# A change to a kernel

A Trainium2 kernel in raw Bass. Each change is traced through the code before it is run; then its result is given, and at the end why.

## The inputs

From the reference program:

~~~python
D_MODEL = 1024
BATCH = 1
SEQ = 512
DEPTH = 2
GRID_W = 64
CTX_LEN = 256
N_MIXERS = 2
NORM_EPS = 1e-6
DN_QK_HEADS = 8
DN_V_HEADS = 16
DN_HEAD_K = 128
DN_HEAD_V = 128
DN_KEY_DIM = DN_QK_HEADS * DN_HEAD_K
DN_VAL_DIM = DN_V_HEADS * DN_HEAD_V
DN_CONV_DIM = 2 * DN_KEY_DIM + DN_VAL_DIM
DN_CONV_K = 5
DN_CHUNK = 64
DN_IN_DIM = DN_CONV_DIM + DN_VAL_DIM + 4 * DN_V_HEADS
DT_MIN = 0.001
DT_MAX = 0.1
ATT_Q_HEADS = 8
ATT_KV_HEADS = 2
ATT_HEAD_DIM = 128
ATT_Q_DIM = ATT_Q_HEADS * ATT_HEAD_DIM
ATT_KV_DIM = ATT_KV_HEADS * ATT_HEAD_DIM
ATT_IN_DIM = ATT_Q_DIM + 2 * ATT_KV_DIM + ATT_Q_DIM
ATT_BLOCK = 128
ROPE_THETA = 10000.0
N_DN_LAYERS = (DEPTH + N_MIXERS - 1) // N_MIXERS
N_ATT_LAYERS = DEPTH // N_MIXERS
F32 = jnp.float32
DEPTH_2 = 1
N_MEM = 256
MAX_POS_OFFSET = 1024
BLOCK = 128
RMS_EPS = 1e-6
NEG_INF = -1e30
MLA_HEADS = 8
MLA_NOPE = 64
MLA_ROPE = 32
MLA_V = 64
MLA_QK_DIM = MLA_NOPE + MLA_ROPE
MLA_Q_RANK = 384
MLA_KV_RANK = 256
DIL_GROUPS = 3
def setup_inputs(seed=0):
    out = dict(first_inputs(seed))
    for name, value in second_inputs(seed + 1).items():
        if name != "x":
            out[name + "_2"] = value
    return out
def setup_inputs(seed=0):
    import zlib
    import numpy as np
    out = dict(_drawn_inputs(seed))
    spreads = {}
    factors = {'norm_g': 6.398,
     'dn_o_norm_g': 8.0,
     'att_q_norm_g': 8.0,
     'att_k_norm_g': 8.0,
     'mla_q_norm_2': 3.714,
     'g_mem_2': 3.301,
     'conv_b_2': 6.98}
    for name, (base, spread) in spreads.items():
        noise = np.random.default_rng([zlib.crc32(name.encode()), seed]).standard_normal(out[name].shape)
        drawn = base * np.exp(spread * noise) if base else spread * noise
        out[name] = __import__('jax').numpy.asarray(drawn.astype(out[name].dtype))
    for name, factor in factors.items():
        out[name] = (out[name] * factor).astype(out[name].dtype)
    return out
~~~

## The kernel

This version passes the check below. Parts that the changes do not touch are left out, as marked.

~~~python
import itertools
import math
from contextlib import ExitStack
import numpy as np
import concourse.bass as bass
from concourse import mybir
F32 = mybir.dt.float32
I32 = mybir.dt.int32
ALU = mybir.AluOpType
ACT = mybir.ActivationFunctionType
AX = mybir.AxisListType.X
MUL, ADD, SUB, MAX = ALU.mult, ALU.add, ALU.subtract, ALU.max
LN_SET = "natural_log_exp_and_others"
T_ALL, T_CTX, T_LAT = 768, 256, 512
# ... lines 15 to 28 left out
class Signals:
    def __init__(self, new_sem):
        self.new_sem, self.sems, self.counts, self.events = new_sem, {}, {}, {}
        self.engine, self.dry = None, True
    def of(self, engine):
        self.engine = engine
# ... lines 35 to 45 left out
    def mark(self, name, *which):
        return self.count((name, *which), self.engine + "_" + STAGE.get(name.split("_")[0], name.split("_")[0]), 1)
    def landed(self, name, *which):
        return self.count((name, *which), name, 16)
    def at(self, name, *which):
        if self.dry:
            return None, 0
        sem, value = self.events[(name, *which)]
        return self.sems[sem], value
class Issued:
    def then_inc(self, sem, by):
        return self
# ... lines 58 to 65 left out
    def wait_ge(self, sem, value):
        pass
# ... lines 68 to 70 left out
    def wait_ge(self, sem, value):
        if self.met.get(id(sem), 0) < value:
            self.met[id(sem)] = value
            self.e.wait_ge(sem, value)
# ... lines 75 to 97 left out
def bc(ap, axis, shape):
    return ap.unsqueeze(axis).to_broadcast(shape)
# ... lines 100 to 176 left out
SEVEN = ("P1", "P2", "P6", "P5", "P7", "P3", "P4")
def dn_order():
    def project(j):
        return [("proj", j, n, part) for n in range(4) for part in range(4)]
    def conv(j, n, first=0, last=5):
        return [("conv", j, n, q) for q in range(first, last)]
    def unit(j, p, name):
        return [("pair", j, p, name, part) for part in range(2)]
# ... lines 185 to 193 stand in the diff
    yield from p[6:8]
    yield "ab", 0
    yield from conv(0, 1)
    yield from p[8:10]
    yield "ab", 1
    yield "silu", 0, 0, 1
    yield "norm_sq", 0, 0
    yield p[10]
    yield "ab", 2
    yield "norm", 0, 0
    yield p[11]
# ... lines 205 to 210 stand in the diff
    yield "kn", 0
# ... lines 212 to 222 stand in the diff
        def z_add(name):
# ... lines 224 to 237 stand in the diff
            if j:
                yield "zg", j - 1
            yield "silu", j, 2, 3
            yield from unit(k, 0, "P3")
            yield "solve", j, 1
            yield "pair_add", k, 0, "P3"
            yield from unit(k, 0, "P4")
# ... lines 245 to 248 left out
            yield from unit(k, 1, "P1") + unit(k, 1, "P2") + unit(k, 1, "P6")
            for i in range(9, 16):
                yield "solve", j, i
            yield from unit(k, 1, "P5")
            yield "solved", j
            yield "pair_add", k, 1, "P2"
            if j:
# ... lines 256 to 271 stand in the diff
                      [("norm_x", k, 0), ("norm", k, 1)] + zh[10:12],
                      z_add("P3") + zh[12:] + [("norm_x", k, 1)], []]
            if j == 0:
                behind = [[x for x in more if x not in z and x != ("pair_add", 0, 2, "P2")] for more in behind]
            if k == 7:
                behind[7] = [("silu", 7, 2, 3)]
        else:
            p = [("mod_k", n, x) for n in (4, 5) for x in range(8)][1:] + zh
            out = [("out", 0, k, (0, 1)) for k in DN_OUT[:14]]
            behind = [*(out[a:a + 2] for a in range(0, 14, 2)), []]
            behind[2] += [("zg", 7)]
# ... lines 283 to 288 stand in the diff
                yield "solve", 7, i
                yield from p[3 + i:4 + i] if i < 6 else p[2 * i - 3:2 * i - 1] if i < 13 else []
# ... lines 291 to 295 left out
                if i == 14:
                    yield "pair_add", 7, 2, "P2"
            yield "solved", 7
            yield "fin_y", 6
            yield "pair_add", 7, 2, "P5"
            yield from p[23:25]
            yield "pair_add", 7, 2, "P7"
            yield from p[25:27]
            yield "pair_add", 7, 2, "P3"
            yield from p[27:]
        for (what, size), more in zip(JOINS, behind):
            for g in range(3):
                yield what, size, j, g
# ... lines 309 to 319 stand in the diff
            for s in range(6):
                within[s] = [out.pop(0)]
            for s in (1, 3):
                after[s] = [out.pop(0)]
        for s in range(6):
            yield "scan_s", j, s, 0
            yield "scan_s", j, s, 1
            yield from scale[s][:1]
            yield "scan_v", j, s, 0
            yield "scan_v", j, s, 1
            yield from scale[s][1:2]
            yield from within[s]
# ... lines 332 to 334 left out
            yield from scale[s][2:]
# ... lines 336 to 338 left out
            if (j, s) == (6, 0):
# ... lines 340 to 355 stand in the diff
        yield "osq", j
# ... lines 357 to 367 left out
    at, live, free, pending = 0, [], list(range(lanes)), []
# ... lines 369 to 385 left out
        while pending and not any(row is x for x in live for row in pending[0][1]):
# ... lines 387 to 395 left out
def gqa_order():
# ... lines 397 to 399 left out
    for i, s in enumerate(own):
# ... lines 401 to 403 left out
        if s[0] == "weights":
            row += 1
            now = min(len(beside), len(beside) * (i + 1) // till)
            if done < 16 <= now:
                yield from beside[done:16]
                yield "att_silu", 0
                silu, done, now = row, 16, max(now, 19)
            yield from beside[done:now]
            if now == len(beside) > done:
                yield "att_silu", 1
                silu = row
# ... lines 415 to 420 left out
def program(nc, D):
    ctx = ExitStack()
    with ctx:
        S = Signals(lambda name: ctx.enter_context(nc.semaphore(name)))
        at, mark, landed = S.at, S.mark, S.landed
        WORDS = 57232
        arena = ctx.enter_context(nc.sbuf_tensor("arena", [128, WORDS], F32))
        ps = ctx.enter_context(nc.psum_tensor("ps", [128, 8, 512], F32))
# ... lines 429 to 436 left out
        def K(name, a=0, b=None):
            lo, hi = CONST[name]
            return cst[:, lo + a:hi if b is None else lo + b]
# ... lines 440 to 442 left out
        ident, ones, eps = K("ident"), K("ones"), K("eps")
# ... lines 444 to 460 left out
        gt, beta, eg, neg_eg, bkdec, gl = (take(192) for _ in range(6))
# ... lines 462 to 464 left out
        o_ms, nbeta = take(12), take(192)
        at_Yf = top[0]
        Yf, PT, AT, Sst = take(6 * 512), take(6 * 512), take(6 * 512), take(512)
        at_XL = top[0]
        rr, vn, vd, qs = (take(512) for _ in range(4))
# ... lines 470 to 473 left out
        sqA, rsA = take(T_ALL), take(T_ALL)
# ... lines 475 to 648 left out
        def cols(x, c, d, h0, n=2):
            a = c * 32 + d * 16 + h0
            return x[:, a:a + n]
# ... lines 652 to 666 left out
            return x.rearrange("p (l m f) -> p m f l", m=4, f=4)
        def grouped(x, g):
# ... lines 669 to 675 stand in the diff
        def place(c, d, h):
            return c * 512 + h * 256 + d * 128
# ... lines 678 to 697 left out
                return [x[:, m * T_PAD:(m + 1) * T_PAD] for m in range(2)]
            return [raw_of(j, 2 * p + m)[:, 2:772] for m in range(2)]
# ... lines 700 to 706 stand in the diff
            return (0, 1, 7) if (j, p) == (7, 2) else PAIR_BANKS[p]
        PAIRS = [(1, 0)]
# ... lines 709 to 712 left out
        def partners(size, d):
            a = (size // 32) * 64 + d * 32
            return bc(K("join", a, a + 32).rearrange("p (b t) -> p b t", t=size), 1, [128, 4, 32 // size, size])
# ... lines 716 to 726 left out
        ROWS = slice(0, 96)
        SCAN = list(zip([0, 1, 2, 3, 4, 5], [1, 0, 5, 4, 3, 2]))
# ... lines 729 to 810 left out
        def sync_program(e):
# ... lines 812 to 817 left out
            for n in range(1, 4):
                e.dma_start(ada0[n], D["ada_w"][n]).then_inc(*landed(f"in_ada{n}", 0))
            held = {}
            def fetch(i):
# ... lines 822 to 830 left out
                if name == "br" and n:
                    e.wait_ge(*at("branch_pe", n - 1, 3))
                    e.dma_start(ring[s][:, 0:2048], parts[0]).then_inc(*landed("br_half", n))
                    e.wait_ge(*at("branch_pe", n - 1, 7))
                    a, parts = 2048, parts[1:]
                for p, part in enumerate(parts):
                    last = p == len(parts) - 1
                    e.dma_start(ring[s][:, a:a + part.shape[1]], part).then_inc(
                        *landed(f"ring{s}", name, n, *([] if last else [p])))
                    a += part.shape[1]
                held[s] = name, n
            def blocks_in(j):
                e.wait_ge(*at("blocks_out", j, 1, 6 if j else 7))
                if j:
                    e.wait_ge(*at("blocks_side", j, 7))
# ... lines 846 to 851 stand in the diff
                        *landed("inverses_out", j, n))
# ... lines 853 to 855 left out
                e.wait_ge(*at("inv_act", j, "turned"))
# ... lines 857 to 868 left out
            for i in range(ahead + 1):
                if i == ahead:
                    e.wait_ge(*at("mu0_u", 7))
                    for q, size in enumerate((16, 32)):
                        for n in range(3):
                            e.dma_start(joined[size][n], D["join"][q]).then_inc(*landed(f"in_joins{size}", n))
                fetch(i)
            for what, *which in dn_order():
                if what == "turn" and which == [7, 1]:
                    e.wait_ge(*at("v", 7, 1))
                    e.dma_start(ada_g, D["ada_w"][4]).then_inc(*landed("in_ada0", 1))
# ... lines 880 to 884 left out
                    fetch(ahead)
# ... lines 886 to 891 stand in the diff
                    for q in range(8):
                        block_out(e, which[0], 0, 2, q).then_inc(*landed("blocks_out", which[0], 0, q))
                elif what == "blocks":
                    for c in range(2, 6):
                        e.wait_ge(*at("inv_dve", which[0], c, "AT"))
                    for q in range(0, 8, 2 if which[0] else 1):
                        block_out(e, which[0], 2, 6, q).then_inc(*landed("blocks_out", which[0], 1, q))
                    blocks_in(*which)
                    if which[0] == 7:
                        e.wait_ge(*at("inv_dve", 7, 5, "PT"))
                        result_in(3, 4, [arena[:, at_sqA:at_sqA + 2 * T_ALL]])
                elif what == "mod_k" and which == [4, 7]:
                    e.wait_ge(*at("mod_pe", 4))
                    result_in(0, 3, [arena[:, mark_raw:mark_raw + 6 * T_ALL]])
                elif what == "mod_k" and which == [5, 7]:
# ... lines 907 to 910 left out
                elif what == "x" and which[:3] == [32, 7, 0]:
                    fetch(DELTA + 1)
                    e.wait_ge(*at("inv_pe", 7, 2, "y", 16))
                    result_in(5, 6, [arena[:, at_joined:at_joined + 2 * T_ALL]])
                    h, x = (y.rearrange("p (k n) -> p k n", k=8) for y in (hT, D["xT"]))
                    e.dma_start(h[:, :, 256:768], x[:, :, 258:770]).then_inc(*landed("in_h", 0))
                    e.dma_start(h[:, :, 0:256], x[:, :, 0:256]).then_inc(*landed("in_h", 1))
                elif what == "solved":
# ... lines 919 to 921 left out
                    for q in range(8):
                        back_turned(e, which[0], q).then_inc(*landed("back_turned", which[0], q))
                    for q in range(0, 8, 2):
                        back(e, which[0], q).then_inc(*landed("back", which[0], q))
            e.wait_ge(*at("scan_o_pe", 7, 5))
            for n in range(3):
                if n == 2:
                    e.wait_ge(*at("fin_pe", 7))
                e.dma_start(ada1[n], D["ada_w"][6 + n]).then_inc(*landed(f"in_ada{n}", 2))
# ... lines 931 to 945 left out
        def tensor_program(e):
            S.of("pe")
            emptied = {b: None for b in range(8)}
            def take_banks(*banks):
                for b in banks:
                    if emptied[b]:
                        e.wait_ge(*at(*emptied[b]))
            def leave_banks(event, *banks):
                for b in banks:
                    emptied[b] = event
# ... lines 956 to 964 left out
            def mod_k(n, k):
# ... lines 966 to 1038 left out
            def ab(step):
                if step == 0:
                    w = slab("ab", 0)
                    e.wait_ge(*here("ab", 0))
# ... lines 1043 to 1049 left out
                    m.then_inc(*mark("ab_pe", "in"))
                    leave_banks(("ab_lg",), 4)
                elif step == 2:
                    e.wait_ge(*at("ab_g"))
                    take_banks(4, 5)
                    for d in range(2):
                        e.matmul(ps[:, 5, d * 96:d * 96 + 96].rearrange("p (c h) -> p c h", c=6),
                                 K("tri", d * 128, d * 128 + 128), gv[:, d], start=True, stop=True)
# ... lines 1058 to 1064 stand in the diff
                if part == 0:
                    e.wait_ge(*here("dn", j))
# ... lines 1067 to 1109 left out
            def turn(j, h):
                e.wait_ge(*at("silu", j, 2 + h))
                b, x = 0 if j == 7 else 2, conv_of(j, 2 + h)
                take_banks(b, b + 1)
                for c in range(6):
                    a = c * 128 + (4 if c >= 2 else 2)
                    m = e.transpose(ps[:, b + c // 4, (c % 4) * 128:(c % 4) * 128 + 128], x[:, a:a + 128], ident)
                m.then_inc(*mark("turn_pe", j, h))
                leave_banks(("v", j, h), b, b + 1)
            def kn(j):
                e.wait_ge(*at("qk", j, 1))
                take_banks(0, 1)
                for c in range(6):
                    m = e.transpose(ps[:, c // 4, (c % 4) * 128:(c % 4) * 128 + 128],
# ... lines 1124 to 1142 stand in the diff
                e.matmul(ps[:, b, 0:128], kc, kc, start=True, stop=True)
                e.matmul(ps[:, b, 128:256], kc, qc, start=True, stop=True).then_inc(*mark("inv_pe", j, c, "KK"))
                leave_banks(("inv_dve", j, c, "QK"), b)
            def turner(U):
                return cst[U, CONST["ident"][0] + U.start:CONST["ident"][0] + U.stop]
            def join_x(j, g):
                b = JOIN_BANKS[g]
                e.wait_ge(*at("inv_act", j, g, "y", 16))
# ... lines 1151 to 1154 left out
                m.then_inc(*mark("inv_pe", j, g, "x", 32))
                leave_banks(("inv_dve", j, g, "x", 32), b)
            def join_p(size, j, g):
# ... lines 1158 to 1160 left out
                else:
                    e.wait_ge(*at("inv_dve", j, g, "x", 32))
# ... lines 1163 to 1291 left out
            for what, *which in dn_order():
# ... lines 1293 to 1296 left out
                elif what == "ab":
                    ab(*which)
                elif what == "mod_k":
                    mod_k(*which)
# ... lines 1301 to 1305 left out
                    turn(*which)
                elif what == "kn":
# ... lines 1308 to 1315 stand in the diff
                    halves_x(*which[1:]) if which[0] == 64 else join_x(*which[1:])
                elif what == "p":
# ... lines 1318 to 1383 left out
            def rows(tag, what, lane, h, q, P, width, b, scores):
# ... lines 1385 to 1398 left out
            for what, *which in gqa_order():
# ... lines 1400 to 1422 left out
                elif what in ("scores", "weights", "turn_p"):
                    lane, h, q = which
# ... lines 1425 to 1539 left out
            for what, *which in lane_order(8, dilated(0)):
# ... lines 1541 to 1555 left out
                else:
                    lane, h, q = which
# ... lines 1558 to 1594 left out
            for g in range(3):
# ... lines 1596 to 1600 left out
                for what, *which in lane_order(4, dilated(g + 1) if g < 2 else memory()):
# ... lines 1602 to 1621 left out
                    else:
                        lane, h, q = which
# ... lines 1624 to 1650 left out
            for what, *which in after_mix:
# ... lines 1652 to 1657 left out
                elif what == "pv":
                    h, = which
                    P = PT_mem[h % 2].rearrange("p (c q) -> p c q", c=2)
# ... lines 1661 to 1669 left out
                elif what in ("scores", "weights", "turn_p"):
                    lane, h, q = which
# ... lines 1672 to 1743 left out
        def scalar_program(e):
            S.of("act")
            def copy(out, x, scale=None):
                if scale is None:
                    return e.activation(out, x, ACT.Copy)
                return e.activation(out, x, ACT.Copy, scale=scale)
# ... lines 1750 to 1784 left out
            e.activation(rstd0, rstd0, ACT.Exp, scale=-0.5).then_inc(*mark("mu0_r", 1))
            for n in (0, 2, 3):
                e.wait_ge(*at("mod_pe", n))
                copy(row[0:2, n * 512:(n + 1) * 512], ps[0:2, n % 2, :]).then_inc(*mark("mod_row", n))
            e.wait_ge(*at("mu0_u", 7))
            e.dma_start(dtb, D["dt_bias"].partition_broadcast(128)).then_inc(*landed("in_dtb"))
            e.dma_start(expa, D["a_log"].partition_broadcast(128)).then_inc(*landed("in_alog"))
            lgv = lg.rearrange("p (c a x) -> p c a x", c=6, a=2)
            tv = tmp.rearrange("p (c x) -> p c x", c=6)
            def dch(x):
                return x.rearrange("p (c d h) -> p d c h", c=6, d=2)
            def ab(step):
                if step == 0:
                    e.wait_ge(*at("ab_pe", "in"))
                    copy(lg, ps[:, 4, 0:384]).then_inc(*mark("ab_lg"))
                    e.wait_ge(*at("ab_lg"))
                    e.activation(tv, lgv[:, :, 0, :], ACT.Exp, scale=-1.0).then_inc(*mark("ab_eb"))
                    e.wait_ge(*at("in_alog"))
                    e.activation(expa, expa, ACT.Exp).then_inc(*mark("ab_ea"))
                elif step == 1:
# ... lines 1805 to 1807 left out
                    e.activation(tm2, tm2, ACT.Exp, scale=-1.0).then_inc(*mark("ab_sp", 1))
                    e.wait_ge(*at("ab_sp", 1))
# ... lines 1810 to 1821 stand in the diff
                e.wait_ge(*at("pads"))
                b1, b2 = PROJ0[n]
                copy(r[:, 260:772], ps[:, b1, :])
                copy(r[:, 2:258], ps[:, b2, 0:256]).then_inc(*mark("raw", j, n))
            def pair_snap(j, p, name):
                if name not in ("P1", "P6", "P7", "P4"):
                    return
# ... lines 1829 to 1836 stand in the diff
                elif j == 7:
                    e.wait_ge(*at("scan_yr", 6, 0, 1))
# ... lines 1839 to 1841 left out
                copy(pair_half(j, p, place_), ps[:, pair_banks(j, p, name)[0], 0:HALF_PAD]).then_inc(*mark(f"pair_{event}", j, p))
            def silu(j, *tiles):
                if j >= 2:
                    e.wait_ge(*at("scan_o_pe", j - 2, 5))
                for n in tiles or range(4):
# ... lines 1847 to 1851 left out
                    e.wait_ge(*at("conv", j, n))
                    e.activation(o1, c[:, 2:258], ACT.Silu)
                    e.activation(o2, c[:, 260:772], ACT.Silu).then_inc(*mark("silu", j, n))
                e.preload_act_table_set(LN_SET)
            def norm(j, n):
                e.wait_ge(*at("nrm_pe", j, n))
                if n:
                    e.wait_ge(*at("qk", j, 0))
                elif j:
                    e.wait_ge(*at("qk", j - 1, 1))
                b = 6 if j else 0
                e.activation(rsA, psf[:, b * 512:b * 512 + T_ALL], ACT.Ln, bias=eps).then_inc(*mark("nrm_ln", j, n))
                e.wait_ge(*at("nrm_ln", j, n))
                if n == 0:
                    m = e.activation(rsA, rsA, ACT.Exp, scale=-0.5, bias=K("lnq"))
                else:
                    m = e.activation(rsA, rsA, ACT.Exp, scale=-0.5)
                m.then_inc(*mark("nrm_r", j, n))
            def kn(j):
                e.wait_ge(*at("kn_pe", j))
                copy(kN[j % 2], psf[:, 0:T_ALL]).then_inc(*mark("kn", j))
            def zg(j):
                for event in ("c11", "c12", "c21", "c22"):
                    e.wait_ge(*at(f"pair_{event}", j, 2))
                e.activation(zg_of(j), zg_of(j), ACT.Silu).then_inc(*mark("z_silu", j))
# ... lines 1877 to 1902 stand in the diff
            def blocks(j):
                e.wait_ge(*at("blocks_in1", j))
                copy(Ab[ROWS, 256:512].rearrange("p (a b) -> p a b", b=16), turned(Ab[ROWS, 512:768])).then_inc(
                    *mark("inv_act", j, "blocks"))
            def solved(j):
                e.wait_ge(*at("solved", j))
                copy(Ab[ROWS, 512:768].rearrange("p (a b) -> p a b", b=16), turned(XT[ROWS, 0:256]))
                copy(XT[ROWS, 512:768].rearrange("p (a b) -> p a b", b=16), turned(XT[ROWS, 256:512])).then_inc(
                    *mark("inv_act", j, "turned"))
            def join_y(size, j, g):
                e.wait_ge(*at("inv_pe", j, g, "y", size))
# ... lines 1914 to 1919 left out
                m.then_inc(*mark("inv_act", j, g, "y", size))
            def halves_y(j, g):
                e.wait_ge(*at("inv_pe", j, g, "y", 64))
# ... lines 1923 to 1926 left out
                m.then_inc(*mark("inv_act", j, g, "y", 64))
# ... lines 1928 to 1930 left out
            def scan_s(j, s, d):
# ... lines 1932 to 1936 left out
                for h in range(2):
                    m = copy(un(qs, 2 * d + h), ps[:, 5 + 2 * d, h * 128:h * 128 + 128],
                             scale=cols(eg, SCAN[s][d], d, 2 * j + h, 1))
                m.then_inc(*mark("scan_qs", j, s, d))
            def scan_v(j, s, d):
# ... lines 1942 to 1944 left out
                for h in range(2):
                    m = copy(un(vn, 2 * d + h), ps[:, 4 + 2 * d, h * 128:h * 128 + 128],
                             scale=cols(beta, SCAN[s][d], d, 2 * j + h, 1))
# ... lines 1948 to 2057 left out
            def rows(tag, what, lane, h, q, P, small, width, b, es, out, freed, biased=False, den=None, nm=None):
# ... lines 2059 to 2070 left out
            for what, *which in gqa_order():
# ... lines 2072 to 2082 left out
                elif what in ("scores", "weights", "turn_p"):
                    lane, h, q = which
# ... lines 2085 to 2087 left out
            for n in range(8):
                o = hT[:, n * T_ALL + 256:(n + 1) * T_ALL]
                e.wait_ge(*at("att_out_ev", n))
                for v in range(2):
                    if n >= 3:
                        e.wait_ge(*at("fin_add", n - 2, v))
                    e.activation(squares2[n % 2][v] if n else (sumA, sumB)[v], o, ACT.Square,
                                 scale=V("final_g", n, n + 1) if v else 1.0).then_inc(*mark("fin_sq", n, v))
# ... lines 2096 to 2138 left out
            def snaps(tag, i, p, name):
# ... lines 2140 to 2143 left out
                place_, event = {"P1": (11, "snap1"), "P6": (12, "snap2"), "P7": (22, "snap3"), "P4": (21, "c21")}[name]
# ... lines 2145 to 2154 left out
            for what, *which in lane_order(8, dilated(0)):
                if what.startswith("dil"):
                    project_dilated(what, *which)
                elif what != "pv":
                    lane, h, q = which
# ... lines 2160 to 2181 left out
            for g in range(3):
                for what, *which in lane_order(4, dilated(g + 1) if g < 2 else memory()):
# ... lines 2184 to 2187 left out
                    elif what != "pv":
                        lane, h, q = which
# ... lines 2190 to 2195 left out
            def gate(br, p, name):
                n, out = 2 * p, seven_out("gate", br, p)
                if name in ("P1", "P6", "P7") and (br or p):
                    before = (br, n - 2) if p else (br - 1, 6)
# ... lines 2200 to 2203 left out
                bias = [V("b_gate", br * 8 + x, br * 8 + x + 1) for x in (n, n + 1)]
# ... lines 2205 to 2217 left out
            for what, *which in after_mix:
# ... lines 2219 to 2230 left out
                elif what in ("scores", "weights", "turn_p"):
                    lane, h, q = which
# ... lines 2233 to 2245 left out
            def up_tap(n):
# ... lines 2247 to 2254 left out
                e.activation(zb[n % 4], up[n % 4][:, 0:512], ACT.Identity, bias=V("conv_b", t, t + 1),
                             scale=V("conv_w", 3 * t, 3 * t + 1)).then_inc(*mark("up_tap", n))
# ... lines 2257 to 2280 left out
        def vector_program(e):
# ... lines 2282 to 2335 left out
            def ab(step):
# ... lines 2337 to 2356 left out
                    e.tensor_scalar(neg_eg, eg, -1.0, None, MUL).then_inc(*mark("ab_neg"))
            def pair_add(j, p, name):
                _, b, c = pair_banks(j, p, name)
                place_, bank, old, new = {"P2": (11, c, "snap1", "c11"), "P5": (12, b, "snap2", "u4"),
# ... lines 2361 to 2365 left out
            def conv(j, n, q):
                cw, r, o = V("conv", 5 * (4 * j + n), 5 * (4 * j + n) + 5), raw_of(j, n), conv_of(j, n)[:, 2:772]
                if q == 0:
                    if j:
                        for event in ("c21", "c22") if n % 2 else ("c11", "c12"):
                            e.wait_ge(*at(f"pair_{event}", j, n // 2))
                        e.wait_ge(*at("v", j - 1, 1))
                    else:
                        e.wait_ge(*at("raw", j, n))
                    e.wait_ge(*at("pads"))
                    e.tensor_scalar(o, r[:, 0:770], cw[:, 0:1], None, MUL).then_inc(*mark("tap", j, n, 0))
                else:
                    e.wait_ge(*at("tap", j, n, q - 1))
                    e.scalar_tensor_tensor(o, r[:, q:q + 770], cw[:, q:q + 1], o, MUL, ADD).then_inc(
                        *(mark("tap", j, n, q) if q < 4 else mark("conv", j, n)))
            def norm_sq(j, n):
                x = (qT, kT)[n][j % 2]
                e.wait_ge(*at("silu", j, n))
# ... lines 2384 to 2388 left out
            def norm_x(j, n):
                x = (qT, kT)[n][j % 2]
                e.wait_ge(*at("nrm_r", j, n))
                e.tensor_tensor(x, x, rsA, MUL).then_inc(*mark("qk", j, n))
            def turn(j, h):
                vv = vN[j % 2][:, 0:2 * T_ALL].rearrange("p (c h e) -> p c h e", c=6, h=2)
                e.wait_ge(*at("turn_pe", j, h))
# ... lines 2396 to 2409 stand in the diff
                e.wait_ge(*at("inv_act", j, c, "KB"))
                e.tensor_tensor(a, o, a, MUL).then_inc(*mark("inv_dve", j, c, "AT"))
            def pt(j, c):
                o = PT[:, c * 512:c * 512 + 512]
                e.wait_ge(*at("inv_dve", j, c, "AT"))
                e.wait_ge(*at("inv_dve", j, c, "QK"))
                e.tensor_tensor(pair(o), pair(o), bc(qk_of(c), 1, [128, 2, 2, 128]), MUL).then_inc(
                    *mark("inv_dve", j, c, "PT"))
            XT4 = XT[ROWS, 0:512].rearrange("p (d j k) -> p d j k", d=2, k=16)
            rows = Ab[ROWS, 0:512].rearrange("p (d k i) -> p d i k", d=2, i=16)
            def solve(j, i):
                t = tmp16[ROWS, 0:2 * i * i].rearrange("p (d j k) -> p d j k", d=2, k=i)
                if i == 1:
                    e.wait_ge(*at("blocks_in0", j))
                    e.wait_ge(*at("inv_act", j, "blocks"))
                    e.wait_ge(*at("unit"))
                else:
                    e.wait_ge(*at("solve", j, i - 1))
                e.tensor_tensor(t, XT4[:, :, 0:i, 0:i], bc(rows[:, :, i, 0:i], 2, [96, 2, i, i]), MUL).then_inc(
# ... lines 2429 to 2432 left out
            def join_x(j, g):
                e.wait_ge(*at("inv_pe", j, g, "x", 32))
                e.tensor_copy(XL[g], ps[:, JOIN_BANKS[g], :]).then_inc(*mark("inv_dve", j, g, "x", 32))
# ... lines 2436 to 2444 left out
                e.tensor_copy(XW[g][:, 0:256], ps[:, JOIN_BANKS[g], 0:256]).then_inc(*mark("inv_dve", j, g, "x", 64))
# ... lines 2446 to 2487 left out
            def sum_o(j):
# ... lines 2489 to 2601 left out
            def rows(tag, what, lane, h, q, P, small, width, b, es, bias=None, den=None, nm=None):
# ... lines 2603 to 2618 left out
            for what, *which in gqa_order():
# ... lines 2620 to 2634 left out
                elif what in ("scores", "weights", "turn_p"):
                    lane, h, q = which
# ... lines 2637 to 2730 left out
            for what, *which in lane_order(8, dilated(0)):
# ... lines 2732 to 2739 left out
                elif what in ("scores", "weights", "turn_p"):
                    lane, h, q = which
# ... lines 2742 to 2744 left out
            for g in range(3):
                for what, *which in lane_order(4, dilated(g + 1) if g < 2 else memory()):
# ... lines 2747 to 2759 left out
                    elif what in ("scores", "weights", "turn_p"):
                        lane, h, q = which
# ... lines 2762 to 2819 left out
            for what, *which in after_mix:
# ... lines 2821 to 2834 left out
                elif what in ("scores", "weights", "turn_p"):
                    lane, h, q = which
# ... lines 2837 to 3098 left out
def layout(a):
    D = {}
# ... lines 3101 to 3114 left out
    conv = cw[:, order, :].transpose(2, 1, 0).reshape(128, 160)
# ... lines 3116 to 3160 left out
def kernel(**inputs):
    import concourse.bacc as bacc
    from concourse.bass_utils import run_bass_kernel_spmd
    arrays = layout({n: np.asarray(v) for n, v in inputs.items()})
    nc = bacc.Bacc("TRN2", target_bir_lowering=False, num_devices=1, dynamic_dma_scratch_size=256)
# ... lines 3166 to 3171 stand in the diff
    r = run_bass_kernel_spmd(nc, [{f"in_{n}": a for n, a in arrays.items()}], core_ids=[0])
    y = np.asarray(r.results[0]["out_y"])
    return np.ascontiguousarray(y.reshape(128, 8, 512).transpose(2, 1, 0)).reshape(1, 512, 1024)
~~~

## The check

Each version is built for the chip and then run in the instruction-level simulator with its race detector on. The run must end, and the outputs must be finite and agree with the reference within bounds. A version can fail by a data race, a semaphore race, a deadlock, NaN or inf, wrong values, a read of memory that it has not written, or a refusal by the build. The simulator fills memory that was never written with NaN and refuses most reads of bytes that still belong to an earlier tile.

## Change 1, to the kernel above

~~~diff
--- before.py
+++ after.py
@@ -185,9 +185,11 @@
     def norms(j, n):
         return [("norm_sq", j, n), ("norm", j, n), ("norm_x", j, n), ("turn", j, n)]
     def scaled(j, *chunks):
-        return [(what, j, c) for c in chunks for what in ("qk", "at")] + [("pt", j, c) for c in chunks]
+        return [(what, j, c) for c in chunks for what in ("qk", "at")]
+    def masked(j):
+        return [("pt", j, c) for c in (4, 2, 5, 0, 1, 3)]
     def grams(*chunks):
-        return [x for c in chunks for x in (("spread", 0, c), ("decay", 0, c))]
+        return [x for c in chunks for x in (("spread", 0, c), ("exp", 0, c))]
     p = project(0)
     yield from p[:6]
     yield from conv(0, 0)
@@ -205,6 +207,7 @@
     yield "norm_x", 0, 0
     yield "norm_sq", 0, 1
     yield "ab", 3
+    yield "ab", 4
     yield "norm", 0, 1
     yield p[12]
     yield "norm_x", 0, 1
@@ -212,11 +215,11 @@
     yield from grams(0, 1)
     yield p[13]
     z = unit(0, 2, "P1") + unit(0, 2, "P2")
-    yield from (("exp", 0, 0), ("exp", 0, 1), ("gram", 0, 0), ("gram", 0, 1), *scaled(0, 0), p[14], *scaled(0, 1))
-    yield from (*grams(4, 2), *conv(0, 2), p[15])
-    yield from (("exp", 0, 4), ("exp", 0, 2), ("gram", 0, 4), ("gram", 0, 2), *grams(3), *z[:1], *scaled(0, 4))
-    yield from (("exp", 0, 3), *scaled(0, 2), ("gram", 0, 3), *z[1:3], *scaled(0, 3), *grams(5), ("exp", 0, 5))
-    yield from (*z[3:], ("gram", 0, 5), *scaled(0, 5), *unit(1, 0, "P1"), *conv(0, 3), ("pair_add", 0, 2, "P2"))
+    yield from (("gram", 0, 0), ("gram", 0, 1), *scaled(0, 0), p[14], *scaled(0, 1))
+    yield from (*grams(4, 2), p[15])
+    yield from (("gram", 0, 4), ("gram", 0, 2), *grams(3), *z[:1], *scaled(0, 4))
+    yield from (*scaled(0, 2), ("gram", 0, 3), *z[1:3], *conv(0, 2, 0, 2), *scaled(0, 3), *grams(5), *conv(0, 2, 2, 3))
+    yield from (*z[3:], ("gram", 0, 5), *scaled(0, 5), ("pair_add", 0, 2, "P2"), *conv(0, 2, 3), *unit(1, 0, "P1"), *conv(0, 3, 0, 2))
     for j in range(8):
         k = j + 1
         zh = [x for name in SEVEN for x in unit(j, 2, name)]
@@ -224,14 +227,16 @@
             return [("pair_add", j, 2, name)]
         yield "clean", j
         if j < 7:
-            yield from unit(k, 0, "P2") + unit(k, 0, "P6")
+            yield from unit(k, 0, "P6") if j else unit(1, 0, "P2") + unit(1, 0, "P6")
             if j:
                 yield "sum_sq", j - 1
             yield "pair_add", k, 0, "P2"
+            yield from [] if j else conv(0, 3, 2, 4)
             yield from unit(k, 0, "P5")
             yield "pair_add", k, 0, "P5"
             if j:
                 yield "gate_o", j - 1
+            yield from [] if j else conv(0, 3, 4)
             yield from unit(k, 0, "P7")
             yield "pair_add", k, 0, "P7"
             yield "blocks", j
@@ -256,16 +261,17 @@
                 yield "fin_y", j - 1
             yield "pair_add", k, 1, "P5"
             yield "turn", j, 0
+            yield from masked(j)[:2]
             yield from unit(k, 1, "P7")
             yield "turn", j, 1
             t = [x for n in range(4) for x in conv(k, n)]
-            yield from t[:2]
+            yield from masked(j)[2:3] + t[:1]
             yield "pair_add", k, 1, "P7"
             yield from unit(k, 1, "P3")
             yield "pair_add", k, 1, "P3"
             yield from unit(k, 1, "P4")
-            yield from (zh[:2] if j else []) + t[2:6]
-            behind = [zh[2:3] + t[6:9], t[9:10] + [("silu", k, 0, 1)] + zh[3:5] + z_add("P2") + t[10:13],
+            yield from (zh[:2] if j else []) + masked(j)[3:4] + t[1:4]
+            behind = [zh[2:3] + masked(j)[4:5] + t[4:9], t[9:10] + [("silu", k, 0, 1)] + masked(j)[5:] + zh[3:5] + z_add("P2") + t[10:13],
                       zh[5:7] + t[13:15],
                       [("norm_sq", k, 0), ("norm_sq", k, 1)] + zh[7:8] + z_add("P5") + t[15:17],
                       t[17:] + [("norm", k, 0)] + zh[8:10] + z_add("P7"),
@@ -283,6 +289,7 @@
             yield from p[:4]
             yield "sum_sq", 6
             yield "gate_o", 6
+            yield from masked(7)
             yield "blocks", 7
             yield "zg", 6
             for i in range(1, 16):
@@ -309,11 +316,13 @@
             yield from more
         within, after, scale = ([[] for _ in range(6)] for _ in range(3))
         if j < 7:
-            within = [[("spread", k, 0)], [("spread", k, 3)], [("spread", k, 4), ("exp", k, 0), ("exp", k, 1)],
-                      [("spread", k, 2)], [("spread", k, 5)], [("gram", k, 4)]]
-            after = [[("spread", k, 1), ("kn", k)], [("decay", k, 0), ("decay", k, 1)],
-                     [("gram", k, 0), ("decay", k, 3)], [("gram", k, 1), ("decay", k, 4)],
-                     [("exp", k, 3), ("decay", k, 2), ("gram", k, 3), ("exp", k, 4)], []]
+            within = [[], [("spread", k, 0)], [("exp", k, 0), ("exp", k, 1), ("spread", k, 3)], [("spread", k, 4)],
+                      [("spread", k, 2)], [("spread", k, 5), ("gram", k, 4)]]
+            after = [[("kn", k)], [("spread", k, 1)], [("gram", k, 0)], [("gram", k, 1)],
+                     [("exp", k, 3), ("gram", k, 3), ("exp", k, 4)], []]
+            if k < 7:
+                after[1] += unit(k + 1, 0, "P1")[:1]
+                after[2] += unit(k + 1, 0, "P1")[1:]
             scale[3:] = scaled(k, 0), scaled(k, 1), scaled(k, 3)
         else:
             out = [("out", 1, k, (0,)) for k in DN_OUT[:14]] + [("out", 1, k, (1,)) for k in DN_OUT[:14]]
@@ -340,16 +349,14 @@
                 yield "turn", 7, 1
             yield from after[s]
         if j < 7:
-            yield "decay", k, 5
             yield "exp", k, 2
             yield "exp", k, 5
-            yield from scaled(k, 4)[:2]
+            yield from scaled(k, 4)
             yield "sum_o", j
-            yield from unit(k + 1, 0, "P1") if k < 7 else [("mod_k", 4, 0)]
+            yield from unit(k + 1, 0, "P2") if k < 7 else [("mod_k", 4, 0)]
             yield "gram", k, 2
             yield "gram", k, 5
-            yield from scaled(k, 2, 5)[:4]
-            yield from (("pt", k, c) for c in (4, 2, 5))
+            yield from scaled(k, 2, 5)
             yield "blocks_out", k
         else:
             yield "sum_o", j
@@ -669,7 +676,8 @@
             if g < 2:
                 return x.rearrange("p (a c) -> p a c", a=4)
             return x.rearrange("p (m f l) -> p m f l", m=4, f=4)
-        GRAM = (0, 1, 1, 3, 0, 3)
+        def gram_bank(j, c):
+            return ((0, 1, 1, 3, 0, 3) if j == 7 else (0, 1, 0, 0, 1, 1))[c]
         PROJ0 = ((6, 7), (2, 3), (6, 7), (2, 3))
         OUT = ((0, 1), (3, 2), (4, 5))
         LEFT = (1, 1, 5, 4, 4, 5)
@@ -700,7 +708,7 @@
         def pair_half(j, p, place_):
             x, t = pair_tiles(j, p)[place_ // 10 - 1], place_ % 10 - 1
             return x[:, HALF_PAD * t:HALF_PAD * (t + 1)]
-        PAIR_BANKS = ((7, 6, 5), (1, 0, 7), (0, 1, 4))
+        PAIR_BANKS = ((3, 6, 5), (1, 0, 7), (0, 1, 4))
         def pair_banks(j, p, name):
             if (j, p) == (0, 2):
                 return 4, 0, 5 if name == "P2" else 1
@@ -846,6 +854,10 @@
                 for d, a in ((1, 512), (0, 0)):
                     e.dma_start(Ab[ROWS, a:a + 256], D["blocks"][0, j, :, :, d].rearrange("q c n -> (q c) n")).then_inc(
                         *landed(f"blocks_in{d}", j))
+            def rows_in(j, g):
+                a = j * 3072 + g * 1024
+                e.dma_start(AT[:, g * 1024:(g + 1) * 1024], D["gsum"][a:a + 1024].partition_broadcast(128)).then_inc(
+                    *landed(f"rows_in{g}", j))
             def inverses_out(j):
                 def out(plane, d, x, n):
                     e.dma_start(D["blocks"][plane, j, :, :, d].rearrange("q c n -> (q c) n"), x).then_inc(
@@ -886,6 +898,17 @@
                 elif what == "fin_y" and which[0] < 6:
                     e.wait_ge(*at("y", *which))
                     e.dma_start(D["scratch"][which[0]], oF).then_inc(*landed("y_out", *which))
+                elif what == "ab" and which == [4]:
+                    e.wait_ge(*at("ab_gt"))
+                    for a, n in ((0, 128), (128, 64)):
+                        e.dma_start(D["gsum"][a * 128:(a + n) * 128].rearrange("(r n) -> r n", n=128),
+                                    vd[0:n, a:a + 128]).then_inc(*landed("gsum_out", a))
+                    e.wait_ge(*at("gsum_out", 128))
+                    for g in range(3):
+                        rows_in(0, g)
+                elif what == "w" and which[1] < 7:
+                    e.wait_ge(*at("inv_pe", which[1], which[2], "w", 64))
+                    rows_in(which[1] + 1, which[2])
                 elif what == "gram" and which[1] == 1:
                     for c in range(2):
                         e.wait_ge(*at("inv_dve", which[0], c, "AT"))
@@ -1058,7 +1081,14 @@
                         e.matmul(ps[:, 5, 192 + d * 96:192 + d * 96 + 96].rearrange("p (c h) -> p c h", c=6),
                                  K("strict", d * 128, d * 128 + 128), gv[:, d], start=True, stop=True)
                     e.matmul(ps[:, 4, 0:192], ones, gt, start=True, stop=True).then_inc(*mark("ab_pe", "sums"))
-                    leave_banks(("ab_gl",), 4, 5)
+                    leave_banks(("ab_G",), 4)
+                    leave_banks(("ab_gl",), 5)
+                elif step == 4:
+                    e.wait_ge(*at("ab_G"))
+                    take_banks(4)
+                    e.transpose(ps[:, 4, 0:128], gt[:, 0:128], ident)
+                    e.transpose(ps[0:64, 4, 128:256], gt[:, 128:192], ident).then_inc(*mark("ab_pe", "rows"))
+                    leave_banks(("ab_gt",), 4)
             def proj(j, n, part):
                 wv = slab("dn", j).rearrange("p (k m) -> p k m", k=8)
                 b1, b2 = PROJ0[n]
@@ -1124,19 +1154,8 @@
                                     kT[j % 2][:, c * 128:c * 128 + 128], ident)
                 m.then_inc(*mark("kn_pe", j))
                 leave_banks(("kn", j), 0, 1)
-            def decay(j, c):
-                b = GRAM[c]
-                e.wait_ge(*at("spread", j, c))
-                take_banks(b)
-                for h in range(2):
-                    for d in range(2):
-                        a = place(c, d, h)
-                        m = e.matmul(ps[:, b, a - c * 512:a - c * 512 + 128], AT[:, a:a + 128],
-                                     K("tri", d * 128, d * 128 + 128), start=True, stop=True)
-                m.then_inc(*mark("inv_pe", j, c, "E"))
-                leave_banks(("inv_act", j, c, "E"), b)
             def gram(j, c):
-                b = GRAM[c]
+                b = gram_bank(j, c)
                 kc, qc = (x[j % 2][:, c * 128:c * 128 + 128] for x in (kT, qT))
                 e.wait_ge(*at("qk", j, 1))
                 take_banks(b)
@@ -1308,8 +1327,6 @@
                     kn(*which)
                 elif what == "pair":
                     pair_product(*which)
-                elif what == "decay":
-                    decay(*which)
                 elif what == "gram":
                     gram(*which)
                 elif what == "x":
@@ -1810,12 +1827,21 @@
                     e.activation(tm2, tm2, ACT.Ln, bias=K("ones", 0, 1), scale=1.0).then_inc(*mark("ab_sp", 2))
                 elif step == 3:
                     e.wait_ge(*at("ab_pe", "sums"))
+                    e.activation(gl, ps[:, 4, 0:192], ACT.Exp)
+                    for d in range(2):
+                        m = copy(gt.rearrange("p (j c h d) -> p d c j h", j=8, c=6, h=2)[:, d],
+                                 ps[:, 5, d * 96:d * 96 + 96].rearrange("p (c j h) -> p c j h", c=6, j=8))
+                    m.then_inc(*mark("ab_G"))
                     for d in range(2):
                         e.activation(dch(eg)[:, d], ps[:, 5, d * 96:d * 96 + 96].rearrange("p (c h) -> p c h", c=6),
                                      ACT.Exp)
-                        e.activation(dch(bkdec)[:, d],
-                                     ps[:, 5, 192 + d * 96:192 + d * 96 + 96].rearrange("p (c h) -> p c h", c=6), ACT.Exp)
-                    e.activation(gl, ps[:, 4, 0:192], ACT.Exp).then_inc(*mark("ab_gl"))
+                        m = e.activation(dch(bkdec)[:, d],
+                                         ps[:, 5, 192 + d * 96:192 + d * 96 + 96].rearrange("p (c h) -> p c h", c=6), ACT.Exp)
+                    m.then_inc(*mark("ab_gl"))
+                elif step == 4:
+                    e.wait_ge(*at("ab_pe", "rows"))
+                    copy(vd[:, 0:128], ps[:, 4, 0:128])
+                    copy(vd[0:64, 128:256], ps[0:64, 4, 128:256]).then_inc(*mark("ab_gt"))
             def proj(j, n):
                 r = raw_of(j, n)
                 e.wait_ge(*at("proj_pe", j, n))
@@ -1829,8 +1855,7 @@
                 place_, event = {"P1": (11, "snap1"), "P6": (12, "snap2"), "P7": (22, "snap3"), "P4": (21, "c21")}[name]
                 e.wait_ge(*at("pair_pe", j, p, name))
                 if p == 0:
-                    for n in range(2, 4):
-                        e.wait_ge(*at("conv", j - 1, n))
+                    e.wait_ge(*at("conv", j - 1, 1 + place_ // 10))
                 elif p == 1:
                     for n in range(2):
                         e.wait_ge(*at("silu", j - 1, n))
@@ -1877,26 +1902,26 @@
                 if j >= 6:
                     e.preload_act_table_set(LN_SET)
             def spread(j, c):
-                if j:
-                    e.wait_ge(*at("inv_pe", j - 1, c // 2, "w", 64))
-                else:
-                    e.wait_ge(*at("ab_neg"))
+                e.wait_ge(*at(f"rows_in{c // 2}", j))
                 for h in range(2):
                     for d in range(2):
-                        a = place(c, d, h)
-                        m = copy(AT[:, a:a + 128], K("strict", d * 128, d * 128 + 128), scale=cols(gt, c, d, 2 * j + h, 1))
+                        a, x = place(c, d, h), j * 24 + c * 4 + h * 2 + d
+                        m = e.activation(AT[:, a:a + 128], AT[:, a:a + 128], ACT.Relu, bias=gt[:, x:x + 1], scale=-1.0)
                 m.then_inc(*mark("spread", j, c))
             def exp(j, c):
-                e.wait_ge(*at("inv_pe", j, c, "E"))
+                e.wait_ge(*at("spread", j, c))
                 if j:
                     e.wait_ge(*at("scan_o_pe", j - 1, LEFT[c]))
-                e.activation(PT[:, c * 512:c * 512 + 512], ps[:, GRAM[c], :], ACT.Exp).then_inc(*mark("inv_act", j, c, "E"))
+                e.activation(PT[:, c * 512:c * 512 + 512], AT[:, c * 512:c * 512 + 512], ACT.Exp, scale=-1.0).then_inc(
+                    *mark("inv_act", j, c, "E"))
             def gram(j, c):
+                e.wait_ge(*at("ab_neg"))
+                e.wait_ge(*at("inv_act", j, c, "E"))
                 e.wait_ge(*at("inv_pe", j, c, "KK"))
                 for h in range(2):
                     for d in range(2):
                         a = place(c, d, h)
-                        m = copy(AT[:, a:a + 128], ps[:, GRAM[c], 0:128], scale=cols(nbeta, c, d, 2 * j + h, 1))
+                        m = copy(AT[:, a:a + 128], ps[:, gram_bank(j, c), 0:128], scale=cols(nbeta, c, d, 2 * j + h, 1))
                 m.then_inc(*mark("inv_act", j, c, "KB"))
             def turned(x):
                 return x.rearrange("p (a b) -> p b a", b=16)
@@ -2396,14 +2421,11 @@
                 a = 0 if j == 7 else 1024
                 e.tensor_copy(vv[:, :, h, :], psf[:, a:a + T_ALL].rearrange("p (c e) -> p c e", c=6)).then_inc(*mark("v", j, h))
             def qk_of(c):
-                lane = {0: 0, 1: 1, 3: 2, 4: 0, 2: 1, 5: 2}[c]
-                return rsA[:, 256 * lane:256 * lane + 256].rearrange("p (d s) -> p d s", d=2)
+                lane, x = {0: (0, rsA), 1: (1, rsA), 3: (2, rsA), 4: (0, sqA), 2: (1, sqA), 5: (2, sqA)}[c]
+                return x[:, 256 * lane:256 * lane + 256].rearrange("p (d s) -> p d s", d=2)
             def qk(j, c):
-                before = {4: 0, 2: 1, 5: 3}.get(c)
                 e.wait_ge(*at("inv_act", j, c, "KB"))
-                if before is not None:
-                    e.wait_ge(*at("inv_dve", j, before, "PT"))
-                e.tensor_tensor(qk_of(c), bc(ps[:, GRAM[c], 128:256], 1, [128, 2, 128]),
+                e.tensor_tensor(qk_of(c), bc(ps[:, gram_bank(j, c), 128:256], 1, [128, 2, 128]),
                                 K("tri").rearrange("p (d s) -> p d s", d=2), MUL).then_inc(*mark("inv_dve", j, c, "QK"))
             def at_(j, c):
                 a, o = AT[:, c * 512:c * 512 + 512], PT[:, c * 512:c * 512 + 512]
@@ -3166,6 +3188,7 @@
     D = {n: nc.dram_tensor(f"in_{n}", a.shape, mybir.dt.from_np(a.dtype), kind="ExternalInput").ap()
          for n, a in arrays.items()}
     D["blocks"] = nc.dram_tensor("blocks", _BLOCKS, F32, kind="Internal").ap()
+    D["gsum"] = nc.dram_tensor("gsum", (192 * 128,), F32, kind="Internal").ap()
     D["scratch"] = nc.dram_tensor("scratch", _SCRATCH, F32, kind="Internal").ap()
     D["out"] = nc.dram_tensor("out_y", (128, 4096), F32, kind="ExternalOutput").ap()
     program(nc, D)
~~~

### Trace

1. The diff, in order.
 - `scaled` loses its `pt` entries. `masked(j)` is new and yields `pt` for chunks 4, 2, 5, 0, 1, 3. `grams` yields spread then exp.
 - An `("ab", 4)` step is added; the j=0 preamble is reordered (conv(0,2), conv(0,3), unit(1,0)).
 - For j<7, `masked(j)` is spread over the inversion phase. For j=7, `masked(7)` stands just before `"blocks", 7`.
 - The scan-phase lists drop decay and move spread, exp and P1/P2.
 - `GRAM` becomes `gram_bank(j, c)`; `PAIR_BANKS[0]` starts with bank 3, formerly 7.
 - Sync gains `rows_in` (DRAM gsum to AT), the gsum store from vd, and a reload after each `w` with j < 7.
 - PE: banks 4 and 5 are released separately, two transposes of gt are added, decay is removed.
 - ACT: G is copied into gt, gt's transpose goes to vd, spread becomes Relu, exp reads AT, gram waits on exp; the p==0 snap waits on one conv.
 - DVE: `qk_of` uses rsA for chunks 0, 1, 3 and sqA for 4, 2, 5; the wait on an earlier PT is removed.
 - A DRAM tensor `gsum` of 192*128 words is added.

2. Arithmetic of the new decay. The old product gave, at [m,n], the sum of g over k with strict[k,m] and tri[k,n], which is G_n - G_m. The new chain is Relu(-AT + gt) = relu(G_m - G_n), then `ACT.Exp, scale=-1.0`. Where n is on the far side of m this is exp(G_n - G_m); elsewhere relu gives 0 and exp gives 1, as an empty sum did. The values agree.

3. Does the gt index agree with the rows? The copy writes `(j c h d)`, strides 24, 4, 2, 1; spread reads x = j*24 + c*4 + h*2 + d. j=0,c=0,h=1,d=0 gives 2; j=7,c=5,h=1,d=1 gives 191. The row load starts at j*3072 + g*1024, which is 24 rows per j and 8 rows per g, and lands in AT at g*1024; row h*2+d of chunk c falls at c*512+h*256+d*128, which is `place`. These match.

4. Who writes vd and gsum before they are read? The PE transposes write bank 4 columns 0:256 (64 partitions for the second); ACT copies exactly those into vd and marks ab_gt; Sync waits for it, stores `vd[0:128, 0:128]` and `vd[0:64, 128:256]`, and waits on the second event, value 32 on one semaphore. The Trainium skill's DMA page says only the full count shows that data has landed; 32 requires both stores in full. All 192 rows exist before any `rows_in`.

5. Can gt be overwritten while PE still reads it? ACT step 3 waits for `"ab_pe", "sums"`, and that increment sits on `ones, gt`, the last matmul. PE's transposes wait for ab_G, and bank 4 is left to ab_G, which follows the Exp that reads bank 4 in ACT's queue. Bank 5 goes to ab_gl, on the last bkdec activation. Closed.

6. Are the new operands legal? Relu with a [128,1] SBUF bias and an immediate scale is within what the ScalarE page of the Trainium skill allows, and it lists relu as a filler in every set, so LN_SET stays usable. Broadcasting a DRAM row to 128 partitions has the same form as dt_bias.

7. AT for later j: `rows_in(which[1] + 1, which[2])` follows a wait on `"inv_pe", j, g, "w", 64`, the same event that guarded the old spread's write to AT. Then `spread` waits for rows_in, exp for spread, and gram for `"inv_act", j, c, "E"` before overwriting AT. The order is complete on the printed lines; JOINS itself is left out.

8. The moved `pt` now keeps qk_of alive much longer. Does anyone overwrite sqA or rsA meanwhile? For j<7, the last of `masked(j)` is in behind[1], and `norm_sq` k is in behind[3]. After those products DVE issues `t[10:13]`, where the second tap waits for the first one's increment, and that covers all earlier DVE work, so norm_sq's write to sqA follows those reads; ACT's `norm` waits for nrm_pe, which needs norm_sq, so rsA is rewritten only afterwards. Closed for j = 0 to 6.

9. Case j=7. The other writer of this memory is Sync, in a branch that the diff does not touch:
 `e.wait_ge(*at("inv_dve", 7, 5, "PT"))` then `result_in(3, 4, [arena[:, at_sqA:at_sqA + 2 * T_ALL]])`.
 `sqA, rsA = take(T_ALL), take(T_ALL)`, so the range of 1536 words is both sqA and rsA. The DMA is therefore allowed once pt(7,5) has completed.

10. Which pt is last at j=7? Before the change the scan lists yielded 0, 1 and 3 with `scaled`, then `for c in (4, 2, 5)`: chunk 5 was last, so this one wait covered every reader. Now `yield from masked(7)` gives 4, 2, 5, 0, 1, 3. After chunk 5 come pt(7,0), pt(7,1), pt(7,3), each executing `bc(qk_of(c), 1, ...)` with `qk_of` in rsA at words 0:256, 256:512, 512:768. The event for chunk 5 is counted three pt increments before the end.

11. Does another wait cover those three? Sync's "blocks" branch waits for `"inv_dve", 7, c, "AT"` for c = 2..5, which precede all of `masked(7)`, then in `blocks_in` for blocks_out and blocks_side, completions of block transfers fed by AT. The visible `masked(7)` comes before `"blocks", 7` in the generator, but that generator is only each engine's program order; Sync does not wait for DVE through it. The body of result_in is left out; its printed arguments name only slots and a destination, and the caller carries the wait for the memory.

12. Could the read be saved by timing? pt(7,0) follows pt(7,5) directly on DVE, while the DMA needs its issue and first-byte time, so the values may well come out right. Yet nothing orders the DMA's write to rsA after the reads by pt(7,0), pt(7,1) and pt(7,3), and the check runs with the race detector.

13. Remaining places. The `before` wait in qk is no longer needed: six lanes in two buffers give every chunk its own 256 words. gram_bank reuses banks 0 and 1 (and 3 at j=7); PE's `take_banks` waits for the QK event, and ACT's KB precedes QK by DVE's wait. Bank 3 for pairs passes through the same bookkeeping. The snap wait on `1 + place_ // 10` asks for conv 2 for P1 and P6 and conv 3 for P7 and P4, by the tile each one writes.

14. Weighing: the new decay path closes by its waits. The fault met on every schedule is the rsA reload at j=7, whose wait names chunk 5 while chunks 0, 1 and 3 now come later. The forecast is an unordered DMA write against VectorE reads of rsA.

Verdict before the run: it fails with a data race (chance of passing: 9 in 100).

### Result

The version failed with a data race.

~~~text
RaceCondition: Single-core race (core 0)
WRITE(arena) without proper synchronization with prior op READ(arena) which is DVE instruction #1275, but this WRITE is only synchronized with DVE instructions through #1274. The current op is SDMA packets on HWDGE queue of SP (qSPDynamicHW) engines 0,1,2,3,4,5,6,7,8,9,10,11,12,13,14,15 (#293 on engine 0).
Prior Instruction I-12535 : DVE TensorTensor out=[dt.float32@arena_set+29771:[[57232, 128], [1, 512]]] in=[dt.float32@arena_set+29771:[[57232, 128], [1, 512]], dt.float32@arena_set+46959:[[57232, 128], [0, 2], [1, 256]]] op=AluOpType.mult  update:S[dve_inv]++1
Current Instruction I-470 :  SP DMACopy wait:S[y_out]>=64 out=[dt.float32@arena_set+46191:[[57232, 128], [1, 1536]]] in=[dt.float32@scratch_set+589824:[[1536, 128], [1, 1536]]] queue=qSPDynamicHW mode=Copy oob_is_err=True cce_op=AluOpType.bypass single_packet=False ant_dge_precooked=True  update:S[in_y3]+=16
~~~

## Trying a fix

Steps 9 to 11 found it. DVE #1275 reads arena word 46959, which is rsA (46191 + 768) and lane 0, so it is pt(7,0). SP's 1536-word write from 46191 is ordered only through #1274, pt(7,5). Its wait must name the last product, pt(7,3).

~~~diff
--- before.py
+++ after.py
@@ -922,5 +922,5 @@
                     blocks_in(*which)
                     if which[0] == 7:
-                        e.wait_ge(*at("inv_dve", 7, 5, "PT"))
+                        e.wait_ge(*at("inv_dve", 7, 3, "PT"))
                         result_in(3, 4, [arena[:, at_sqA:at_sqA + 2 * T_ALL]])
                 elif what == "mod_k" and which == [4, 7]:
~~~

VectorE runs pt for chunks 4, 2, 5, 0, 1, 3 in queue order, so the count of chunk 3 covers every reader of sqA and rsA. No circular wait is visible, since those products need only earlier QK and AT events. The simulator had reached this late transfer without an earlier complaint. What remains is a fault after it, or wrong values from a left-out user of sqA or rsA; both seem less likely than a pass. Chance of passing: 84 in 100.

The patched version passed the check.

The run confirms that waiting for chunk 3 ends the race and causes no deadlock; the patched version was not run on a chip. It cures the fault: VectorE's queue order puts all six products of `masked(7)` at or before the awaited count. Sync now starts this load, and what follows it in its queue, only after the last three products; starting the load while they ran was the race itself. The printed lines show no second place to mend.

## Why change 1 failed

The rule comes from the code and the message: a DMA may overwrite a buffer that compute engines read only when the waits or explicit drains in front of it cover every such reader, and for readers in one compute engine's in-order queue the last of them is enough. Before the change chunks 0, 1 and 3 were multiplied inside `scaled` and chunk 5 came last, so one wait covered them all. The Trainium skill's architecture overview calls unsynchronised concurrent access a real hazard, so a chip could read overwritten `rsA`. No chip run here shows whether timing would hide that.

The trace in hindsight. Steps 9 and 10 decided it and hold: the unchanged wait on chunk 5, and chunks 0, 1 and 3 moved behind it.

Some steps rested on left-out lines. Step 2 took the layout of the `tri` and `strict` tables and the sign of the decay sums as given. Step 8 assumed that `norm_sq` writes `sqA`. Step 11 assumed what feeds the block transfers and that `result_in` adds no covering wait. The failing run settles the last point: no other wait covered the read. The patched version keeps the new decay path, and its pass supports step 2's values under the simulator.

To carry over. When a change reorders the operations that read a buffer, find every wait that names one of them as the last reader, including those on DMA queues in untouched code, and check that it, with the other waits, still covers every reader.
